# A change to a kernel

A Trainium2 kernel in raw Bass. Each change is traced through the code before it is run; then its result is given, and at the end why.

## The inputs

From the reference program:

~~~python
D_MODEL = 1024
BATCH = 1
SEQ = 1024
DEPTH = 1
DEC_BATCH = 8
DEC_SEQ = 4
PAST_LEN = 2048
PAGE_SIZE = 128
M_HEADS = 4
M_HEAD_DIM = D_MODEL // 8
D_A = M_HEADS * M_HEAD_DIM
CONV_W = 4
M_CHUNK = 128
N_HEADS = 8
HEAD_DIM = D_MODEL // 16
D_B = N_HEADS * HEAD_DIM
KV_GROUPS = 2
HEADS_PER_GROUP = N_HEADS // KV_GROUPS
KV_W = KV_GROUPS * HEAD_DIM
CMP_STRIDE = 16
CMP_BLOCK = 2 * CMP_STRIDE
SLC_BLOCK = 64
N_SELECT = 16
WINDOW = 512
Q_BLOCK = 128
D_FF = -(-8 * D_MODEL // (3 * 256)) * 256
RMS_EPS = 1e-6
NEG = -1e30
BIG = 1e30
SIZES = (2 * D_A, D_A, D_A, M_HEADS, M_HEADS, D_B, KV_W, KV_W, KV_W, KV_W, KV_W, KV_W, 3 * N_HEADS, 2 * D_MODEL)
SPLITS = tuple(int(s) for s in np.cumsum(SIZES)[:-1])
D_IN = sum(SIZES)
kernel_name = "hybrid_mlstm_nsa_decoder_step"
~~~

The reference program's inputs, by name, type and shape:

~~~text
x_prompt: float32 [1, 1024, 1024]
x_sample: float32 [8, 4, 1024]
cache_k_cmp: float32 [1, 160, 128, 2, 64]
cache_v_cmp: float32 [1, 160, 128, 2, 64]
cache_k_slc: float32 [1, 160, 128, 2, 64]
cache_v_slc: float32 [1, 160, 128, 2, 64]
state_k_win: float32 [1, 8, 512, 2, 64]
state_v_win: float32 [1, 8, 512, 2, 64]
state_conv: float32 [1, 8, 3, 1024]
state_C: float32 [1, 8, 4, 128, 128]
state_n: float32 [1, 8, 4, 128]
state_m: float32 [1, 8, 4]
page_table: int32 [8, 16]
norm_mix: float32 [1, 1024]
w_in: float32 [1, 1024, 5408]
b_in: float32 [1, 5408]
conv_w: float32 [1, 4, 1024]
conv_b: float32 [1, 1024]
cmp_pos_k: float32 [1, 32, 64]
cmp_pos_v: float32 [1, 32, 64]
cmp_proj_k: float32 [1, 64, 64]
cmp_proj_v: float32 [1, 64, 64]
m_norm: float32 [1, 512]
w_a: float32 [1, 512, 1024]
w_b: float32 [1, 512, 1024]
w_o: float32 [1, 1024, 1024]
norm_ffn: float32 [1, 1024]
w_ffn_in: float32 [1, 1024, 5632]
w_ffn_out: float32 [1, 2816, 1024]
norm_final: float32 [1024]
~~~

## The kernel

This version passes the check below. Parts that the changes do not touch are left out, as marked.

~~~python
import math
from contextlib import ExitStack
import numpy as np
import concourse.bass as bass
from concourse import mybir
F32 = mybir.dt.float32
I32 = mybir.dt.int32
F32R = mybir.dt.float32r
U32 = mybir.dt.uint32
ALU = mybir.AluOpType
ACT = mybir.ActivationFunctionType
AX = mybir.AxisListType
P = 128
DM = 1024
KD = DM // P
SEQ = 1024
NB, NT = 8, 4
NS_TOK = NB * NT
TOK = SEQ + NS_TOK
QT = SEQ // P
TT = QT + 1
PAST, PAGE = 2048, 128
MH, MD = 4, 128
# ... lines 24 to 26 left out
HG = NH // NG
# ... lines 28 to 31 left out
NBLK = PAST // SBLK + 1
WIN = 512
DFF = 2816
FT = DFF // P
# ... lines 36 to 51 left out
    def __init__(self, eng, sem, start=0):
        self.eng, self.sem, self.n = eng, sem, start
# ... lines 54 to 93 left out
        off = spare
# ... lines 95 to 101 left out
        self.s_x = [k.sem(f"cmp_strides_loaded{i}") for i in range(2)]
# ... lines 103 to 109 left out
        for half in range(2):
# ... lines 111 to 114 left out
        for kv, src in enumerate((k.cmp_proj_k, k.cmp_proj_v)):
# ... lines 116 to 135 left out
        for half in range(2):
# ... lines 137 to 140 left out
        for kv, src in enumerate((k.o_k_cmp, k.o_v_cmp)):
# ... lines 142 to 150 left out
        for half in range(2):
# ... lines 152 to 158 left out
        for level, half in enumerate((8, 4, 2)):
# ... lines 160 to 205 left out
class ChunkGates:
# ... lines 207 to 244 left out
    def take_tokens(self, act, group, src):
        for which, col in enumerate((0, 32)):
            dst = self.token[:, which, :, 4 * group:4 * group + 4].rearrange("p h c -> p c h")
# ... lines 248 to 332 left out
    def store(self, sp):
        k = self.k
        sp.wait_ge(self.s_args, 2)
        sp.dma_start(k.o_m[0][0], self.m_end[:, :, QT - 1]).then_inc(self.s_stored, 16)
        sp.dma_start(k.o_m[1][0].rearrange("b h -> h b"), self.m_s1[:]).then_inc(self.s_stored, 16)
# ... lines 338 to 353 left out
    def take_columns(self, dve):
# ... lines 355 to 357 left out
        dst = k.gate_cols[:, 0:QT, :, :].rearrange("p c q h -> p q h c")
# ... lines 359 to 368 left out
        src = self.spread[0:NS_TOK, :].rearrange("p (q x) -> p q x", q=4)[:, :, 0:MH]
# ... lines 370 to 388 left out
def stage_project(k):
    nc, ps = k.nc, k.ps
    KB, NRAW, NSPLIT, LEAD = 4, 2, 3, 2
    PER = KD // KB
# ... lines 393 to 395 left out
    NJ = len(feats)
    NBK = NJ * PER
# ... lines 398 to 402 left out
    square, square_d = (k.at(f"x_square_{e}", k.ROWS_OFF + (TT + i) * DM * 4, [P, DM]) for i, e in enumerate(("act", "dve")))
# ... lines 404 to 407 left out
    off = k.RING_OFF
# ... lines 409 to 415 left out
    tmp = [k.at(f"feat_tmp{i}", k.AQ_OFF + i * TOK * 4, [P, TOK]) for i in range(2)]
# ... lines 417 to 420 left out
    off = k.AT_OFF + 2 * TOK * 4
# ... lines 422 to 436 left out
    s_x = [k.sem(f"x_loaded{i}") for i in range(3)]
    s_clear, s_rows, s_rows_t = k.sem("rows_cleared"), k.sem("rows_loaded"), k.sem("rows_turned")
    s_const, s_ss, s_ssd = k.sem("constants"), k.sem("sum_squares_act"), k.sem("sum_squares_dve")
# ... lines 440 to 442 left out
    s_xt, s_xh, s_xl, s_xout = k.sem("norm_x_turned"), k.sem("hT_h_ready"), k.sem("hT_l_ready"), k.hT_stored
    s_raw = [k.sem(f"fm_raw_full{i}") for i in range(NRAW)]
    s_wh, s_wl, s_used = k.sem("fm_w_h"), k.sem("fm_w_l"), k.sem("fm_block_used")
# ... lines 446 to 481 left out
    with nc.Block() as block:
        @block.sync
        def _(sp):
# ... lines 485 to 493 left out
            def store(j):
                kind = feats[j][0]
                r = rows_of.index(kind)
                sp.wait_ge(s_ft_out, 3 * (j + 1))
                rows = staged[r][:] if r < 4 else k.rows[:, :, (R_VS, R_VW)[r - 4]:(R_VS, R_VW)[r - 4] + GD]
                o_p, o_s = {"kc": k.o_k_cmp, "vc": k.o_v_cmp, "ks": k.o_k_slc, "vs": k.o_v_slc, "kw": k.o_k_win,
                            "vw": k.o_v_win}[kind]
                rest = s_staged if r < 4 else s_store
                done = s_cmp_rows if kind in ("kc", "vc") else rest
                t0 = QT // 2 if kind in ("kw", "vw") else 0
                sp.dma_start(o_p[0, 0].rearrange("(t p) g d -> p t (g d)", p=P), rows[:, t0:QT, :]).then_inc(done, 16)
                if t0:
                    for b in range(NB):
                        dst = o_s[0, b, WIN - NT:].rearrange("t g d -> t (g d)")
                        sp.dma_start(dst, rows[NT * b:NT * (b + 1), QT, :]).then_inc(rest, 16)
                else:
                    sp.dma_start(o_s[0].rearrange("b t g d -> (b t) (g d)"), rows[0:NS_TOK, QT, :]).then_inc(rest, 16)
# ... lines 511 to 517 left out
            for n in range(NRAW, NBK):
# ... lines 519 to 522 left out
                if NBK - 24 <= n < NBK - 8 and n % 2 == 0:
                    part, kd = (n - NBK + 24) // 8, (n - NBK + 24) % 8
# ... lines 525 to 579 left out
        def _(act):
# ... lines 581 to 703 left out
            for n in range(NBK + 4):
                j, half = n // PER, n % PER
# ... lines 706 to 727 left out
        def _(dve):
# ... lines 729 to 734 left out
            def mean(lot):
                a, b = X_LOTS[lot]
                dve.wait_ge(s_ss, (1, 3, 5)[lot])
                dve.wait_ge(s_ssd, (1, 2, 4)[lot])
                dve.tensor_scalar(k.rstd_x[:, a:b], k.ss_x[:, a:b], 1.0 / DM, EPS, ALU.mult, ALU.add).then_inc(s_mean, 1)
            def rstd(lot):
                a, b = X_LOTS[lot]
                dve.wait_ge(s_root, lot + 1)
                dve.reciprocal(k.rstd_x[:, a:b], k.rstd_x[:, a:b]).then_inc(s_rstd, 1)
                dve.wait_ge(s_rstd, lot + 1)
# ... lines 745 to 808 left out
            for n in range(NBK):
                j, half = n // PER, n % PER
# ... lines 811 to 837 left out
        def _(pe):
# ... lines 839 to 883 left out
            for n in range(NBK):
                j, half, kt0 = n // PER, n % PER, n % PER * KB
# ... lines 886 to 919 left out
def stage_mlstm(k):
    nc, ps = k.nc, k.ps
    V1 = MD + 1
    def first_queries(pool):
        src = k.aq[:, :, 0:P]
# ... lines 925 to 932 left out
    off = k.SPARE_OFF
# ... lines 934 to 945 left out
    off = k.WORK_OFF
# ... lines 947 to 954 left out
    den, r, tmp, shift = (work(f"ln_{name}", [P, TT, MH]) for name in ("den", "r", "tmp", "shift"))
# ... lines 956 to 1005 left out
    with nc.Block() as block:
# ... lines 1007 to 1246 left out
        def _(dve):
# ... lines 1248 to 1250 left out
            def scaled_queries(c):
# ... lines 1252 to 1255 left out
                else:
                    dve.wait_ge(s_zero, 5)
                    for h in range(MH):
                        dst = q_b[:, h, :].rearrange("p (b x) -> p b x", b=NB)[:, :, 0:NT]
# ... lines 1260 to 1352 left out
class SampleTables:
    def __init__(self, k):
        self.half, self.wa = NB // 2, WIN // P
        self.rows = NH * NT
        off = k.KT_OFF
# ... lines 1358 to 1367 left out
        self.before = k.at("block_before", off, [P, NBLK, NBLK])
        off += NBLK * NBLK * 4
        assert off <= k.CMP_OFF
        off = k.ROWS_OFF
# ... lines 1372 to 1382 left out
        self.tmp, self.tmp2 = col("row_tmp", 32), col("row_tmp2", 32)
# ... lines 1384 to 1436 left out
    def fill_bias(self, dve, link):
        tmp, tmp2 = self.tmp, self.tmp2
# ... lines 1439 to 1448 left out
def stage_nsa_prompt(k):
    nc, ps = k.nc, k.ps
# ... lines 1451 to 1455 left out
    off = k.CMP_END
# ... lines 1457 to 1465 left out
    part = k.at("out_part", off, [P, HG * P])
    off += HG * P * 4
    assert off <= k.TOP
    off = k.ATTN_OFF
# ... lines 1470 to 1523 left out
    with nc.Block() as block:
# ... lines 1525 to 1683 left out
        def _(dve):
# ... lines 1685 to 1689 left out
            def biased_slc(u):
# ... lines 1691 to 1696 left out
                two = ps[:, 0:2, :].rearrange("p a n -> p (a n)")
                dve.tensor_tensor_reduce(s_buf[u % NS][:, 0:keys], two[:, 0:keys], k.dist[:, SEQ - keys:SEQ], -SLOPES[h],
                                         -3 * NEG, ALU.add, ALU.min, top[:, u % NS, 0:1]).then_inc(s_ta, 1)
            def biased_win_cmp(u):
# ... lines 1701 to 1705 left out
                two = ps[:, 2:4, :].rearrange("p a n -> p (a n)")
# ... lines 1707 to 1767 left out
def stage_nsa_samples(k):
    nc, ps = k.nc, k.ps
    HALF = NB // 2
    R = NH * NT
# ... lines 1772 to 1776 left out
    q_pad, new_bias, same, token_of, rel_c, before, rel = (t.q_pad, t.new_bias, t.same, t.token_of, t.rel_c, t.before,
                                                           t.rel)
    slope, head_hot, win_mask = t.slope, t.head_hot, t.win_mask
    GT = 512
    assert 2 * KD * GT * 4 <= k.ROWS_OFF - k.HT_OFF
    KB, NW, NBLOCK = 4, 2, 4 * KD
# ... lines 1783 to 1787 left out
    off = k.QK_OFF
    score = k.at("sample_scores", off, [P, CMP + P])
    off += (CMP + P) * 4
    NX = 4
# ... lines 1792 to 1825 left out
    part, imp, rank = col("block_part", NBLK), col("importance", NBLK), col("block_rank", NBLK)
# ... lines 1827 to 1835 left out
    s_x = [t.s_rows0] + [k.sem(f"sample_rows_loaded{i}") for i in range(1, NX)]
# ... lines 1837 to 1845 left out
    KLOTS = (STRIDE + WA) // 4
# ... lines 1847 to 1873 left out
    with nc.Block() as block:
# ... lines 1875 to 2070 left out
        def evacuate(eng, copy, which, h, n):
# ... lines 2072 to 2082 left out
            if n < HALF * KLOTS:
# ... lines 2084 to 2087 left out
                dst = kt[:, c * 512:(c + 1) * 512] if c < KLOTS - 1 else ktw[:]
# ... lines 2089 to 2141 left out
        def _(dve):
# ... lines 2143 to 2145 left out
            for h in range(2):
# ... lines 2147 to 2210 left out
                for g in range(NG):
# ... lines 2212 to 2214 left out
                    dst = k.bT[rows, :, t0:t0 + HALF * NT].rearrange("p i (b t) -> p b i t", b=HALF)
                    ins = dve.tensor_copy(dst, src)
                ins.then_inc(s_out, 1)
class Back:
    KB = 4
    NRAW, NSPLIT, LEAD = 5, 3, 2
    GT = 512
    GH = (TOK - GT) // 2
    HT = TOK // 2
    HC = HT // 2
# ... lines 2225 to 2230 stand in the diff
    def __init__(self, k):
        self.k = k
        KB, HT, HC = self.KB, self.HT, self.HC
        nc = k.nc
        R = k.ROWS_OFF
# ... lines 2236 to 2242 left out
        assert k.VA_OFF + 2 * act_bytes <= k.AT_OFF
        W = R
        M = W + 45632
        tile_bytes, cell = HT * 4, 14 * HC * 4
# ... lines 2247 to 2254 stand in the diff
        rings = [(first_half + 2 * cell, "merge"), (W + 14336, "o")]
        assert rings[0][0] + self.NSPLIT * 4096 <= k.TOP - half
        self.w_h = [k.at(f"{n}_w_h{i}", off + i * 4096, [P, KB, P], F32R) for off, n in rings for i in range(self.NSPLIT)]
        self.w_l = [k.at(f"{n}_w_l{i}", off + i * 4096 + 2048, [P, KB, P], F32R) for off, n in rings
                    for i in range(self.NSPLIT)]
        off = k.SPARE2_OFF
        self.sig = [k.at(f"merge_sigmoid{i}", off + i * TOK * 4, [P, TOK]) for i in range(2)]
        self.tmp = k.at("merge_product", off + 2 * TOK * 4, [P, 4, HC])
        assert off + 3 * TOK * 4 <= k.HB_OFF
# ... lines 2264 to 2270 stand in the diff
        assert off + 8448 + 5120 <= k.HT_OFF and off + 12672 + 32 <= k.HT_OFF
        raw_at = [W + 6144, W + 26624]
        self.f_raw = [k.at(f"ffn_raw{i}", raw_at[i], [P, 2, KD, P]) for i in range(self.FRAW)]
        self.f_down = [k.at(f"ffn_down_raw{i}", raw_at[i], [P, 4, 4 * P]) for i in range(self.FRAW)]
        sums_at = (W, W + 2048, W + 4096, W + 38912)
# ... lines 2276 to 2279 left out
        self.rows = k.at("ffn_act_rows", W + 40960, [P, 2, 2, HC])
        assert W + 40960 + 4224 <= M
        self.mix = [k.at(f"mixed{i}", M + i * cell, [P, 7, 2, HC]) for i in range(8)]
        self.mix_r = [k.at(f"mixed_parts{i}", M + i * cell, [P, 7, 2, HC], F32R) for i in range(8)]
# ... lines 2284 to 2291 stand in the diff
        self.NM = len(blocks)
        self.tiles = [j // 2 + KB * (j % 2) for j in range(KD)]
        for hf in range(2):
            for f in self.tiles:
                blocks += [("o", 0, f), ("o", KB, f)]
        self.blocks, self.NBK = blocks, len(blocks)
        self.ends = [src in "ab" or kt0 == KB for src, kt0, _ in blocks]
        n_dma, self.full_at, self.raw_slot, self.raw_before = [0] * self.NRAW, [], [], []
        for n, (src, _, _) in enumerate(blocks):
# ... lines 2301 to 2314 left out
        for hf, groups in enumerate((((0, 1, 2, 3), (4, 5, 6, 7)), ((0, 1, 2), (3, 4, 5), (6, 7)))):
# ... lines 2316 to 2322 left out
        self.slot_at = {(f, self.ORDER[i], h): n + 1 for n, (f, i, hs) in enumerate(slots) for h in hs}
        self.granule_done = [self.slot_at[f, self.ORDER[i], 1] for _, f, i, _, _ in granules[:self.n_in]]
# ... lines 2325 to 2332 left out
        self.s_h, self.s_l, self.s_used = k.sem("w_h_ready"), k.sem("w_l_ready"), k.sem("w_block_used")
        self.s_xh, self.s_xl = k.sem("operand_h_ready"), k.sem("operand_l_ready")
        self.s_early = [k.sem(f"early_gate_loaded{i}") for i in range(2)]
        self.s_sig, self.s_mul, self.s_y = k.sem("merge_sigmoids"), k.sem("merge_products"), k.sem("y_ready")
        self.s_x = [k.sem(f"x_rows_loaded{i}") for i in range(2)]
        self.s_xt, self.s_xt_copied, self.s_x1 = k.sem("x_turned"), k.sem("xT_copied"), k.sem("x1_ready")
        self.s_sq, self.s_ss, self.s_tot = k.sem("x1_squared"), k.sem("x1_summed"), k.sem("x1_totals")
        self.s_ms, self.s_root, self.s_rs = k.sem("x1_mean_squares"), k.sem("x1_roots"), k.sem("x1_rstd_ready")
        self.s_chain, self.s_gfin = k.sem("back_chain"), k.sem("norm_final_cols_loaded")
# ... lines 2342 to 2348 stand in the diff
                                                         k.sem("silu_rows_scaled"), k.sem("act_rows_ready"))
        self.s_stored = k.sem("act_rows_stored")
        self.s_ain = [k.sem(f"act_group_loaded{i}") for i in range(len(self.act_groups))]
        self.s_ah, self.s_al, self.s_dn, self.s_x2 = (k.sem("act_h_ready"), k.sem("act_l_ready"),
                                                      k.sem("down_column_done"), k.sem("x2_ready"))
        self.s_en, self.s_et, self.s_ec = k.sem("early_normed"), k.sem("early_turned"), k.sem("early_copied")
# ... lines 2355 to 2360 left out
    def half(self, t, hf):
        return t[:, hf * self.HT:(hf + 1) * self.HT]
    def two(self, t):
        return t.rearrange("p (c n) -> p c n", c=2)
    def cell(self, hf, kt):
# ... lines 2366 to 2370 left out
    def weights(self, g):
# ... lines 2372 to 2377 left out
        which, kt = {"p1": (0, 0), "p2": (0, self.KB), "p4": (1, self.KB)}[name]
        return raw[:, which, kt:kt + self.KB]
    def n_tiles(self, g):
        return len(self.granules[g][2]) if self.granules[g][0] == "out" else self.KB
    def wait_weights(self, eng, g):
# ... lines 2383 to 2389 stand in the diff
                return self.mix[c + kt - a][:, self.MIX[name]], n
    def weight_sum(self, eng, f, i):
        KB, KD_, load = self.KB, 2 * self.KB, f
        raw, s = self.f_raw[load % self.FRAW], self.sums
        a11, a12, a21, a22 = raw[:, 0, 0:KB], raw[:, 0, KB:KD_], raw[:, 1, 0:KB], raw[:, 1, KB:KD_]
        if i == 0:
            eng.wait_ge(self.s_fraw[load % self.FRAW], self.load_full[load])
# ... lines 2397 to 2406 stand in the diff
    KB, NRAW, NSPLIT, LEAD, NM, NBK = m.KB, m.NRAW, m.NSPLIT, m.LEAD, m.NM, m.NBK
    HT, HC, GT, AHEAD, NSLOT, FRAW = m.HT, m.HC, m.GT, m.AHEAD, m.NSLOT, m.FRAW
    NG_, NIN, NSL = len(m.granules), m.n_in, m.n_slots
    NLOAD = len(m.loads)
# ... lines 2411 to 2417 stand in the diff
        return t if d >= D_TURN and r == 0 and t < HT // XT else None
    with nc.Block() as block:
        @block.sync
        def _(sp):
# ... lines 2422 to 2426 left out
            def ffn_load(n):
# ... lines 2428 to 2434 left out
                full = m.s_fraw[n % FRAW]
# ... lines 2436 to 2444 left out
            def store(f, c):
                sp.wait_ge(m.s_act, 2 * f + (2 - c))
                sp.dma_start(m.act_copy[:, f, :, c, :].rearrange("h p n -> p h n"), m.rows[:, c]).then_inc(m.s_stored, 16)
            def act_load(n):
                hf, a, b, name, c = m.act_groups[n]
                sp.wait_ge(m.s_fused, m.slot_at[LAST, name, 1])
                sp.wait_ge(m.s_stored, 32 * min(b, FT) if hf == 0 else 32 * FT)
                for kt in range(a, b):
                    sp.dma_start(m.mix[c + kt - a][:, m.MIX[name]], m.act_copy[hf, kt]).then_inc(m.s_ain[n], 16)
            for n, (src, kt, f) in enumerate(m.blocks):
# ... lines 2455 to 2458 left out
                if m.raw_before[n] >= 0:
                    sp.wait_ge(m.s_l, m.raw_before[n] + 1)
                slot, full = m.raw[m.raw_slot[n]], m.s_raw[m.raw_slot[n]]
                cols = slice(f * P, (f + 1) * P)
                if src == "b":
                    for g in range(NG):
                        sp.dma_start(slot[g * HD:(g + 1) * HD], w_b[g, :, :, cols]).then_inc(full, 16)
                elif src == "a":
                    sp.dma_start(slot[:], w_a[:, :, cols]).then_inc(full, 16)
                elif src == "o":
                    sp.dma_start(slot[:], w_o[:, kt:kt + KB, cols]).then_inc(full, 16)
                else:
                    c = C_MRG + (src == "gate_b") * DM + f * P
# ... lines 2472 to 2497 stand in the diff
                if po >= 2 * KD:
# ... lines 2499 to 2505 stand in the diff
                    pool.dma_start(dst[:, 0:4, :], xp[0:512, cols].rearrange("(t p) d -> p t d", p=P)).then_inc(full, 16)
                    pool.dma_start(dst[0:16, 4, :], xp[512:528, cols]).then_inc(full, 16)
                else:
                    pool.dma_start(dst[:, 0:3, :], xp[528:912, cols].rearrange("(t p) d -> p t d", p=P)).then_inc(full, 16)
# ... lines 2510 to 2537 stand in the diff
                if n >= NBK:
                    return
                act.wait_ge(m.s_raw[m.raw_slot[n]], m.full_at[n])
                if n >= NSPLIT:
                    act.wait_ge(m.s_used, n - NSPLIT + 1)
                act.copy(m.w_h[m.split_slot(n)][:], m.raw[m.raw_slot[n]][:]).then_inc(m.s_h, 1)
            def early_gate(g):
                if g >= 2 * KD:
                    return
                f, part = g // 2, g % 2
                if f:
                    act.wait_ge(m.s_mul, g - 1)
                act.dma_start(m.sig[part][:, 0:GT], k.gate_copy[part * KD + f]).then_inc(m.s_early[part], 16)
# ... lines 2551 to 2555 left out
            for n, (src, _, f) in enumerate(m.blocks[:NM]):
# ... lines 2557 to 2560 left out
                if src.startswith("gate") and m.ends[n]:
                    part = int(src == "gate_b")
# ... lines 2563 to 2577 left out
            def square_tile(n):
                hf, f = n // KD, n % KD
                if hf < 2:
                    act.wait_ge(m.s_x1, n + 1)
                else:
                    act.wait_ge(m.s_x2, KD)
                if f == 0:
                    if hf:
                        act.wait_ge(m.s_tot, hf)
                elif f > 1:
                    act.wait_ge(m.s_ss, 7 * hf + f - 1)
                src = m.half(k.x1[:, m.tiles[f], :], hf % 2)
                act.activation(m.square[:] if f else m.ss[:], src, ACT.Square).then_inc(m.s_sq, 1)
            def root(n):
                rs = m.rs[:, :, n % 2, :]
                act.wait_ge(m.s_ms, n + 1)
                act.activation(rs, rs, ACT.Sqrt).then_inc(m.s_root, 1)
            def weighted(po):
# ... lines 2596 to 2603 stand in the diff
                col = k.c_norm_ffn + f
                act.activation(dst, m.two(m.half(k.x1[:, f, :], hf)), ACT.Copy, scale=k.cols[:, col:col + 1])\
                   .then_inc(m.s_gm, 1)
            def mixed_high(n, hf, kt, rows):
                c = m.cell(hf, kt)
                act.wait_ge(m.s_mix, n + 1)
                act.copy(m.mix_r[c][:, rows, 0, :], m.mix[c][:, rows, 1, :]).then_inc(m.s_mixh, 1)
            def granule_high(g):
                if g >= NG_:
                    return
                m.wait_weights(act, g)
                if g < NSLOT:
                    act.wait_ge(m.s_used, min(NBK, NBK - 2 + g))
                else:
                    act.wait_ge(m.s_fused, m.granule_done[g - NSLOT])
                nt = m.n_tiles(g)
                act.copy(m.f_h[g % NSLOT][:, 0:nt], m.weights(g)).then_inc(m.s_fh, 1)
            def act_high(a):
                if a >= NG_ - NIN:
                    return
# ... lines 2624 to 2631 stand in the diff
                bank = 4 * (f % 2) + 2 * int(name == "p5")
                if f:
                    if name == "p1":
# ... lines 2635 to 2639 left out
                elif name == "p6":
                    act.wait_ge(m.s_ss, 14)
# ... lines 2642 to 2647 left out
            for po in range(2 * KD):
# ... lines 2649 to 2663 left out
                if po and po % 2 == 0:
                    q = po // 2 - 1
                    mixed_high(q, q // KB, q % KB, slice(0, 7))
                if po == 2 * KD - 1:
                    granule_high(0)
                    granule_high(1)
# ... lines 2670 to 2679 stand in the diff
                    before, j, halves = m.slots[s - 1]
                    if j < 2:
# ... lines 2682 to 2687 stand in the diff
                    root(1)
                if i in (5, 6):
                    c = 6 - i
# ... lines 2691 to 2702 stand in the diff
                    root(2)
                t = early_turn(d - 1)
                if t is not None:
# ... lines 2706 to 2708 left out
                    act.copy(m.e_rows[t % 2][0:XT].rearrange("p (a n) -> p a n", a=2), ps[0:XT, 6:8, :]).then_inc(m.s_ec, 1)
# ... lines 2710 to 2714 left out
        def _(dve):
            link = Chain(dve, m.s_chain)
            def split(n):
# ... lines 2718 to 2721 left out
                dve.tensor_tensor(m.w_l[i][:], m.raw[m.raw_slot[n]][:], m.w_h[i][:].bitcast(F32), ALU.subtract)\
                   .then_inc(m.s_l, 1)
            def split_operand(src, h, l, kd, n):
                dve.wait_ge(m.s_xh, n + 1)
                dve.tensor_tensor(l[:, kd, :], src[:, kd, :], h[:, kd, :].bitcast(F32), ALU.subtract).then_inc(m.s_xl, 1)
            for n in range(LEAD):
                split(n)
            for kd in range(MH):
                split_operand(k.aT, m.a_h, m.a_l, kd, kd)
            for n, (src, _, f) in enumerate(m.blocks[:NM]):
                split(n + LEAD)
                if n == 0:
                    for kd in range(HG):
                        split_operand(k.bT, m.b_h, m.b_l, kd, MH + kd)
                if src in "ab":
                    part = int(src == "b")
                    dve.wait_ge(m.s_sig, 2 * f + part + 1)
                    dve.wait_ge(m.s_used, n + 1)
                    sig = m.sig[part][:].rearrange("p (c n) -> p c n", c=4)
                    if part == 0:
                        for hf in range(2):
                            ins = dve.tensor_tensor(m.two(m.y[hf][:, f, :]), sig[:, 2 * hf:2 * hf + 2], m.pair(4 + 2 * hf), ALU.mult)
                    else:
                        if f:
# ... lines 2746 to 2751 stand in the diff
            def rstd(n):
                rs = m.rs[:, :, n % 2, :]
                dve.wait_ge(m.s_root, n + 1)
                dve.reciprocal(rs, rs).then_inc(m.s_rs, 1)
            def mix_first(hf, kt):
                rows = m.mix[m.cell(hf, kt)][:, :, 1, :]
                dve.wait_ge(m.s_gm, KD * hf + 2 * kt + 1)
                return dve.tensor_tensor(rows[:, 1], rows[:, 3], rows[:, 0], ALU.subtract)
# ... lines 2760 to 2770 left out
            def granule_low(g):
                if g >= NG_:
                    return
                nt = m.n_tiles(g)
                dve.wait_ge(m.s_fh, g + 1)
                dve.tensor_tensor(m.f_l[g % NSLOT][:, 0:nt], m.weights(g), m.f_h[g % NSLOT][:, 0:nt].bitcast(F32),
                                  ALU.subtract).then_inc(m.s_fl, 1)
            def act_lower(a):
                if a >= NG_ - NIN:
# ... lines 2780 to 2786 stand in the diff
                if f == 0:
                    dve.wait_ge(m.s_rs, 2)
                dve.tensor_tensor(m.rows[:, c], m.rows[:, c], m.rs[:, c], ALU.mult).then_inc(m.s_gs, 1)
            def scale_silu(f, c):
                dve.wait_ge(m.s_silu, 2 * f + 2 - c)
                dve.tensor_tensor(m.rows[:, c], m.rows[:, c], m.rs[:, c], ALU.mult).then_inc(m.s_us, 1)
            def multiply(f, c):
# ... lines 2794 to 2796 left out
                    up = m.kept["p5"][:]
                else:
# ... lines 2799 to 2806 stand in the diff
                if po == KD + 1:
                    mean(0)
# ... lines 2809 to 2814 left out
                if po < KB:
                    for kd in (2 * po, 2 * po + 1):
                        split_operand(m.y[1], m.y_h[1], m.y_l[1], kd, MH + HG + KD + kd)
                if po % 2 and po > 2:
                    q = (po - 3) // 2
                    mixed_low(q, q // KB, q % KB, slice(0, 7))
# ... lines 2821 to 2839 stand in the diff
                X, Y = m.pair(bank), m.pair(bank + 2)
                if hs[-1] == 0:
# ... lines 2842 to 2844 left out
                if i == 4:
                    dve.wait_ge(m.s_keep, m.kept_at[f, "p6", 1])
                    dve.wait_ge(m.s_fused, s)
# ... lines 2848 to 2860 left out
                if i == 6:
                    dve.wait_ge(m.s_fused, s)
# ... lines 2863 to 2871 left out
                    scale_silu(f, 0)
            n_dn = 0
# ... lines 2874 to 2905 stand in the diff
            quarters = [(4 + c, slice(c * HC, (c + 1) * HC)) for c in range(4)]
            operand = {"gate_a": (k.h_b[0], k.h_b[1], 0), "gate_b": (k.h_b[0], k.h_b[1], 0), "a": (m.a_h, m.a_l, 0),
                       "b": (m.b_h, m.b_l, MH)}
            for n, (src, kt0, f) in enumerate(m.blocks[:NM]):
                gate = src.startswith("gate")
                if kt0 == 0:
                    if gate and (f or src == "gate_b"):
                        pe.wait_ge(m.s_sig, 2 * f + int(src == "gate_b"))
                    elif not gate and (f or src == "b"):
                        pe.wait_ge(m.s_mul, 2 * f + int(src == "b"))
                h, l, base = operand[src]
                pe.wait_ge(m.s_l, n + 1)
# ... lines 2918 to 2931 left out
            for po in range(2 * KD):
# ... lines 2933 to 2935 left out
                for part in range(2):
# ... lines 2937 to 2942 left out
                    pe.wait_ge(m.s_l, n + 1)
                    for kt in range(KB):
                        if po % KD == 0:
                            pe.wait_ge(m.s_xl, MH + HG + KD * hf + part * KB + kt + 1)
# ... lines 2947 to 2949 left out
                    mm.then_inc(m.s_used, 1)
                    if part == 0:
                        if po == 0:
                            pe.wait_ge(m.s_mul, 2 * KD)
                        else:
                            pe.wait_ge(m.s_xt_copied, po)
# ... lines 2956 to 2962 stand in the diff
                    totals(0)
            for s, (f, i, hs) in enumerate(m.slots):
                g, name = 7 * f + i, m.ORDER[i]
                w_h, w_l = m.f_h[g % NSLOT], m.f_l[g % NSLOT]
                bank = 4 * (f % 2) + 2 * int(name in ("p5", "p3", "p2"))
# ... lines 2968 to 2993 left out
                for kt in range(KB):
                    for j in range(3):
                        w, part = (w_l if j == 0 else w_h), int(j == 1)
# ... lines 2997 to 3001 left out
                mm.then_inc(m.s_fused, 1)
                if s == 7:
# ... lines 3004 to 3010 stand in the diff
                    for n3, (w, x) in enumerate(((m.f_l, h), (m.f_h, l), (m.f_h, h))):
                        for c in range(2):
                            mm = pe.matmul(ps[:, 2 * j + c, 0:HC], w[g % NSLOT][:, j, :], x[:, c, :],
                                           start=(kt == 0 and n3 == 0), stop=(kt == FT - 1 and n3 == 2))
# ... lines 3015 to 3017 left out
            pe.wait_ge(m.s_act, 2 * (FT - 1))
            for g in (NIN, NIN + 1):
                down(g, (0, 1))
            pe.wait_ge(m.s_act, 2 * FT)
            for g in (NIN, NIN + 1):
                down(g, (2, 3)).then_inc(m.s_fused, 1)
# ... lines 3024 to 3049 left out
def stage_final(k):
    nc, ps = k.nc, k.ps
    NX, T0 = TOK // XT, TOK // 2 // XT
    off = k.ROWS_OFF
    weight = k.at("final_weight", off, [P, DM])
    off += DM * 4
    square = k.at("final_square", off, [P, DM])
# ... lines 3057 to 3059 left out
    ss = k.at("final_square_sums", off, [P, NX])
    rs = k.at("final_rstd", off + 64, [P, NX])
    s_w, s_turn, s_ss, s_rs, s_y = (k.sem("final_weight_loaded"), k.sem("final_turned"), k.sem("final_ss"),
# ... lines 3063 to 3120 left out
class Kit:
# ... lines 3122 to 3124 left out
    def at(self, name, offset, shape, dtype=F32):
        return self.nc.alloc_sbuf_tensor_at(name, shape, dtype, offset=self.BASE + offset)
# ... lines 3127 to 3134 left out
    def sem(self, name):
        s = self.nc.alloc_semaphore(name)
        self.stage_sems.append(s)
        return s
# ... lines 3139 to 3143 left out
    ROWS_OFF = HT_OFF + KD * TOK * 4
    KT_OFF = ROWS_OFF + TT * R_END * 4
    VA_OFF = KT_OFF + 4 * TOK * 4
    AQ_OFF = VA_OFF + (TT * MH * (MD + 1) * 4 + 31) // 32 * 32
    AT_OFF = AQ_OFF + HG * TOK * 4
    QK_OFF = AT_OFF + MH * TOK * 4
# ... lines 3150 to 3154 left out
    TOP = 229376 - 16512 - 32
# ... lines 3156 to 3168 left out
        k.ps = ctx.enter_context(nc.psum_tensor("banks", [P, 8, 512], F32))
# ... lines 3170 to 3191 left out
        k.rows = k.at("token_rows", k.ROWS_OFF, [P, TT, R_END])
# ... lines 3193 to 3201 left out
        k.x1 = k.at("x1T", k.HT_OFF, [P, KD, TOK])
        k.rs = k.at("x1_rstd", k.SPARE2_OFF, [P, TOK])
# ... lines 3204 to 3235 left out
~~~

## The check

Each version is built for the chip and then run in the instruction-level simulator with its race detector on. The run must end, and the outputs must be finite and agree with the reference within bounds. A version can fail by a data race, a semaphore race, a deadlock, NaN or inf, wrong values, a read of memory that it has not written, or a refusal by the build. The simulator fills memory that was never written with NaN and refuses most reads of bytes that still belong to an earlier tile.

## Change 1, to the kernel above

~~~diff
--- before.py
+++ after.py
@@ -2225,6 +2225,7 @@
     NSLOT = 4
     AHEAD = NSLOT - 1
     FRAW = 2
+    NACT = 3
     ORDER = ("p1", "p5", "p6", "p3", "p7", "p2", "p4")
     MIX = {"p1": 0, "p5": 1, "p6": 2, "p3": 5, "p7": 3, "p2": 4, "p4": 6}
     SUMS = {"p5": 0, "p6": 1, "p3": 2, "p7": 3}
@@ -2247,8 +2248,8 @@
         half = KD * tile_bytes
         first_half = M + 4 * cell
         assert M + 8 * cell <= k.TOP
-        y_at = [(k.AT_OFF, k.QK_OFF, k.QK_OFF), (W + 26624, k.TOP - half, W + 26624 + half)]
-        assert y_at[1][2] + half == M + cell and M + cell <= k.AT_OFF and k.QK_OFF + half <= first_half
+        y_at = [(k.AT_OFF, k.QK_OFF + half, k.QK_OFF), (W + 26624, k.TOP - half, W + 26624 + half)]
+        assert y_at[1][2] + half == M + cell and M + cell <= k.AT_OFF and k.QK_OFF + 2 * half <= first_half + cell
         self.y_h = [k.at(f"y_h{i}", y_at[i][0], [P, KD, HT], F32R) for i in range(2)]
         self.y = [k.at(f"merged_yT{i}", y_at[i][1], [P, KD, HT]) for i in range(2)]
         self.y_l = [k.at(f"y_l{i}", y_at[i][2], [P, KD, HT], F32R) for i in range(2)]
@@ -2264,7 +2265,7 @@
         self.rs = k.at("x1_rstd_cols", off, [P, 2, 2, HC])
         self.ss = k.at("x1_square_sums", off + 4224, [P, HT])
         self.square = k.at("x1_square", off + 6336, [P, HT])
-        self.x_rows = k.at("x_rows", off + 8448, [P, 2, 5, P])
+        self.x_rows = [k.at(f"x_rows{i}", at, [P, 2, 5, P]) for i, at in enumerate((first_half + cell, off + 8448))]
         self.kept = {n: k.at(f"kept_{n}", off + at, [P, 2, HC]) for n, at in (("p1", 8448), ("p5", 10560), ("u2", 6336))}
         self.e_rows = [k.at(f"early_rows{i}", off + 4224 + i * DM * 4, [P, DM]) for i in range(2)]
         self.g_final = k.at("norm_final_cols", off + 12672, [P, KD])
@@ -2284,8 +2285,9 @@
         self.act_copy = nc.dram_tensor("act_copy", [2, FT, P, 2, HC], F32, kind="Internal").ap()
         self.act_groups = [(0, 0, 4, "p1", 0), (0, 4, 8, "p1", 4), (0, 8, 16, "p5", 0), (0, 16, FT - 1, "p6", 0),
                            (0, FT - 1, FT, "p6", FT - 17), (1, 0, 6, "p3", 2), (1, 6, 14, "p7", 0), (1, 14, FT, "p2", 0)]
-        ring_cells = [("p6", 6), ("p6", 7), ("p3", 0), ("p3", 1)]
-        self.a_ring = [[self.mix_r[c][:, self.MIX[name]] for name, c in ring_cells[2 * i:2 * i + 2]] for i in range(2)]
+        ring_cells = [("p6", 6), ("p6", 7), ("p3", 0), ("p3", 1), ("p4", 0), ("p4", 1)]
+        self.a_ring = [[self.mix_r[c][:, self.MIX[name]] for name, c in ring_cells[2 * i:2 * i + 2]]
+                       for i in range(self.NACT)]
         blocks = []
         for f in range(KD):
             blocks += [("gate_a", 0, f), ("gate_a", KB, f), ("a", 0, f), ("gate_b", 0, f), ("gate_b", KB, f), ("b", 0, f)]
@@ -2342,7 +2344,7 @@
         self.s_gm, self.s_mix, self.s_mixh, self.s_mixl = (k.sem("x1_weighted"), k.sem("tokens_mixed"), k.sem("mixed_h"),
                                                            k.sem("mixed_l"))
         self.s_fraw = [k.sem(f"ffn_raw_full{i}") for i in range(self.FRAW)]
-        self.s_sum = [k.sem("ffn_first_w_sums_ready"), k.sem("ffn_w_sums_ready")]
+        self.s_sum = k.sem("ffn_w_sums_ready")
         self.s_fh, self.s_fl, self.s_fused = k.sem("ffn_w_h_ready"), k.sem("ffn_w_l_ready"), k.sem("ffn_slot_done")
         self.s_keep, self.s_add = k.sem("products_kept"), k.sem("products_added")
         self.s_gs, self.s_silu, self.s_us, self.s_act = (k.sem("gate_rows_scaled"), k.sem("silu_done"),
@@ -2383,7 +2385,7 @@
         kind, f, i, kt, load = self.granules[g]
         eng.wait_ge(self.s_fraw[load % self.FRAW], self.load_full[load])
         if kind == "in" and self.ORDER[i] in self.SUMS:
-            eng.wait_ge(self.s_sum[f > 0], 4 * max(f - 1, 0) + self.SUMS[self.ORDER[i]] + 1)
+            eng.wait_ge(self.s_sum, 4 * f + self.SUMS[self.ORDER[i]] + 1)
     def act_column(self, hf, kt):
         for n, (h, a, b, name, c) in enumerate(self.act_groups):
             if h == hf and a <= kt < b:
@@ -2397,10 +2399,10 @@
         if f:
             eng.wait_ge(self.s_fl, self.low(f - 1, ("p5", "p6", "p3", "p7")[i]))
         if i in (1, 2):
-            eng.wait_ge(self.s_sum[f > 0], 4 * max(f - 1, 0) + i)
+            eng.wait_ge(self.s_sum, 4 * f + i)
         out, a, b, op = ((s[0], a21, a22, ALU.add), (s[1], s[0][:], a11, ALU.subtract), (s[2], a12, s[1][:], ALU.subtract),
                          (s[3], a11, a21, ALU.subtract))[i]
-        eng.tensor_tensor(out[:], a, b, op).then_inc(self.s_sum[f > 0], 1)
+        eng.tensor_tensor(out[:], a, b, op).then_inc(self.s_sum, 1)
 def stage_back(k):
     nc, ps = k.nc, k.ps
     m = Back(k)
@@ -2411,7 +2413,7 @@
     LAST_GATE = NM - 1
     LAST = FT - 1
     NGRP = 2
-    D_SQUARE, D_TOTAL, D_ROOT, D_NORM, D_TURN, TURN_STEP = 2, 13, 14, 18, 29, 5
+    D_SQUARE, D_TOTAL, D_ROOT, D_NORM, D_TURN, TURN_STEP = 2, 13, 14, 18, 35, 5
     D0 = NIN + NGRP * FT
     def early_turn(d):
         t, r = divmod(d - D_TURN, TURN_STEP)
@@ -2472,26 +2474,24 @@
                     sp.dma_start(slot[:], w_in[:, kt:kt + KB, c:c + P]).then_inc(full, 16)
             for n in range(1, NLOAD):
                 if n == FT + 1:
-                    for i in range(4):
-                        act_load(i)
+                    act_load(0)
+                    act_load(1)
                 ffn_load(n)
-                if 2 <= n <= FT + 1:
+                if 2 <= n <= FT:
                     for c in (1, 0):
                         store(n - 2, c)
                 if n == FT + 1:
+                    act_load(2)
+                    store(LAST, 1)
+                if n == FT + 2:
+                    store(LAST, 0)
+                    act_load(3)
                     act_load(4)
-                    for i in range(5, 8):
-                        act_load(i)
                     sp.dma_start(m.g_final[:], k.norm_final.rearrange("(k p) -> p k", p=P)).then_inc(m.s_gfin, 16)
+                if FT + 3 <= n < FT + 6:
+                    act_load(n - FT + 2)
         @block.gpsimd
         def _(pool):
-            for f in range(KD):
-                pool.wait_ge(m.s_mul, 2 * (f + 1))
-                for hf in range(2):
-                    y = m.y[hf][:, f, :]
-                    pool.tensor_tensor(m.two(y), m.two(y), m.tmp[:, 2 * hf:2 * hf + 2, :], ALU.add).then_inc(m.s_y, 1)
-            pool.wait_ge(m.s_y, 2 * KD)
-            pool.wait_ge(m.s_used, NM)
             xp = k.x_prompt[0]
             xs = k.x_sample.rearrange("b t d -> (b t) d")
             def rows(po):
@@ -2499,7 +2499,9 @@
                     return
                 hf, f = po // KD, m.tiles[po % KD]
                 cols = slice(f * P, (f + 1) * P)
-                dst, full = m.x_rows[:, po % 2], m.s_x[po % 2]
+                dst, full = m.x_rows[po >= 2][:, po % 2], m.s_x[po % 2]
+                if po == 2:
+                    pool.wait_ge(m.s_y, 2 * KD)
                 if po >= 2:
                     pool.wait_ge(m.s_xt, po - 1)
                 if hf == 0:
@@ -2510,28 +2512,8 @@
                     pool.dma_start(dst[0:112, 3, :], xp[912:SEQ, cols]).then_inc(full, 16)
                     pool.dma_start(dst[112:P, 3, :], xs[0:16, cols]).then_inc(full, 16)
                     pool.dma_start(dst[0:16, 4, :], xs[16:NS_TOK, cols]).then_inc(full, 16)
-            def add_square(n):
-                hf, f = n // KD, n % KD
-                if f == 0:
-                    return
-                pool.wait_ge(m.s_sq, n + 1)
-                if f > 1:
-                    pool.wait_ge(m.s_ss, 7 * hf + f - 1)
-                pool.tensor_tensor(m.ss[:], m.ss[:], m.square[:], ALU.add).then_inc(m.s_ss, 1)
-            rows(0)
-            rows(1)
             for po in range(2 * KD):
-                rows(po + 2)
-                if po:
-                    add_square(po - 1)
-            pool.wait_ge(m.s_l, NBK)
-            for i in range(4):
-                if i == 3:
-                    pool.wait_ge(m.s_used, NBK)
-                m.weight_sum(pool, 0, i)
-            add_square(2 * KD - 1)
-            for kd in range(KD):
-                add_square(2 * KD + kd)
+                rows(po)
         @block.scalar
         def _(act):
             def split(n):
@@ -2596,8 +2578,8 @@
                 hf, f = po // KD, m.tiles[po % KD]
                 c = m.cell(hf, f % KB)
                 act.wait_ge(m.s_x1, po + 1)
-                if hf == 0 and f % KB >= 2:
-                    act.wait_ge(m.s_xl, MH + HG + 2 * KD)
+                if hf == 0:
+                    act.wait_ge(m.s_xl, MH + HG + (2 * KD if f % KB >= 2 else KD))
                 elif hf:
                     act.wait_ge(m.s_used, NBK if f % KB == 3 else NM + 2 * KD)
                 dst = m.mix[c][:, 0:4:3, 1, :] if f < KB else m.mix[c][:, 4:6, 1, :]
@@ -2624,8 +2606,11 @@
                 _, hf, _, kt, _ = m.granules[NIN + a]
                 src, group = m.act_column(hf, kt)
                 act.wait_ge(m.s_ain[group], 16 * (m.act_groups[group][2] - m.act_groups[group][1]))
-                act.wait_ge(m.s_fused, m.granule_done[NIN + a - 2] if a >= 2 else m.slot_at[LAST, "p3", 1])
-                act.copy(m.a_ring[a % 2][0], src).then_inc(m.s_ah, 1)
+                if a >= m.NACT:
+                    act.wait_ge(m.s_fused, m.granule_done[NIN + a - m.NACT])
+                else:
+                    act.wait_ge(m.s_fused, m.slot_at[LAST, "p3" if a < 2 else "p4", 1])
+                act.copy(m.a_ring[a % m.NACT][0], src).then_inc(m.s_ah, 1)
             def keep(f, name, hs):
                 act.wait_ge(m.s_fused, m.slot_at[f, name, hs[-1]])
                 h = slice(hs[0], hs[-1] + 1)
@@ -2670,10 +2655,6 @@
             granule_high(2)
             weighted(2 * KD - 2)
             weighted(2 * KD - 1)
-            mixed_high(KD - 1, 1, KB - 1, slice(0, 2))
-            granule_high(3)
-            mixed_high(KD, 1, KB - 1, slice(2, 7))
-            square_tile(2 * KD - 1)
             for s, (f, i, hs) in enumerate(m.slots):
                 g = 7 * f + i
                 if s:
@@ -2682,6 +2663,13 @@
                         keep(before, m.ORDER[j], halves)
                     elif j == 2 and halves[-1] == 1:
                         keep(before, "p6", (0, 1))
+                if s == 1:
+                    granule_high(3)
+                    mixed_high(KD - 1, 1, KB - 1, slice(0, 2))
+                if s == 2:
+                    mixed_high(KD, 1, KB - 1, slice(2, 7))
+                if s == 3:
+                    square_tile(2 * KD - 1)
                 if hs[-1] == 1 and g:
                     granule_high(g + AHEAD)
                 if s == 8:
@@ -2691,12 +2679,12 @@
                     act.wait_ge(m.s_gs, 2 * f + (2 - c))
                     act.activation(m.rows[:, c], m.rows[:, c], ACT.Silu).then_inc(m.s_silu, 1)
                 if i == 6 and f == LAST:
-                    act_high(0)
-                    act_high(1)
+                    for a in range(m.NACT):
+                        act_high(a)
             for g in range(NIN, NG_):
                 d = g - D0
                 granule_high(g + AHEAD)
-                act_high(g - NIN + 2)
+                act_high(g - NIN + m.NACT)
                 if D_SQUARE <= d < D_SQUARE + KD:
                     square_tile(2 * KD + d - D_SQUARE)
                 if d == D_ROOT:
@@ -2746,6 +2734,22 @@
                             dve.wait_ge(m.s_y, 2 * f)
                         ins = dve.tensor_tensor(m.tmp[:], sig, m.banks(), ALU.mult)
                     ins.then_inc(m.s_mul, 1)
+                    if n == NM - 3:
+                        for kd in range(KD - 1):
+                            split_operand(m.y[0], m.y_h[0], m.y_l[0], kd, MH + HG + kd)
+                    if part:
+                        dve.wait_ge(m.s_mul, 2 * (f + 1))
+                        for hf in range(2):
+                            y = m.two(m.y[hf][:, f, :])
+                            dve.tensor_tensor(y, y, m.tmp[:, 2 * hf:2 * hf + 2, :], ALU.add).then_inc(m.s_y, 1)
+            def add_square(n):
+                hf, f = n // KD, n % KD
+                if f == 0:
+                    return
+                dve.wait_ge(m.s_sq, n + 1)
+                if f > 1:
+                    dve.wait_ge(m.s_ss, 7 * hf + f - 1)
+                dve.tensor_tensor(m.ss[:], m.ss[:], m.square[:], ALU.add).then_inc(m.s_ss, 1)
             def mean(n):
                 dve.wait_ge(m.s_tot, n + 1)
                 dve.tensor_scalar(m.rs[:, :, n % 2, :], m.pair(6), 1.0 / DM, EPS, ALU.mult, ALU.add).then_inc(m.s_ms, 1)
@@ -2780,7 +2784,7 @@
                     return
                 _, hf, _, kt, _ = m.granules[NIN + a]
                 dve.wait_ge(m.s_ah, a + 1)
-                h, l = m.a_ring[a % 2]
+                h, l = m.a_ring[a % m.NACT]
                 dve.tensor_tensor(l, m.act_column(hf, kt)[0], h.bitcast(F32), ALU.subtract).then_inc(m.s_al, 1)
             def scale_gate(f, c):
                 dve.wait_ge(m.s_add, 3 * f + (1 if c else 3))
@@ -2799,8 +2803,7 @@
                     dve.wait_ge(m.s_fused, m.slot_at[f, "p4", 1])
                     up = m.pair(4 * (f % 2))
                 dve.tensor_tensor(m.rows[:, c], m.rows[:, c], up, ALU.mult).then_inc(m.s_act, 1)
-            for kd in range(KD):
-                split_operand(m.y[0], m.y_h[0], m.y_l[0], kd, MH + HG + kd)
+            split_operand(m.y[0], m.y_h[0], m.y_l[0], KD - 1, MH + HG + KD - 1)
             for po in range(2 * KD):
                 hf, f = po // KD, m.tiles[po % KD]
                 n = NM + 2 * po
@@ -2821,19 +2824,28 @@
                 if po == KD + 3:
                     rstd(0)
                 if po == 2 * KD - 1:
+                    dve.wait_ge(m.s_l, NBK)
+                    m.weight_sum(dve, 0, 0)
+                    m.weight_sum(dve, 0, 1)
                     granule_low(0)
+                    m.weight_sum(dve, 0, 2)
                     granule_low(1)
+                if po:
+                    add_square(po - 1)
                 dve.wait_ge(m.s_used, n + 2)
                 dve.wait_ge(m.s_xt_copied, po + 1)
                 x1 = m.two(m.half(k.x1[:, f, :], hf))
                 dve.tensor_tensor(x1, x1, m.pair(2 * (po % 2)), ALU.add).then_inc(m.s_x1, 1)
+            mix_first(1, KB - 1).then_inc(m.s_mix, 1)
             granule_low(2)
-            mix_first(1, KB - 1).then_inc(m.s_mix, 1)
             dve.wait_ge(m.s_mix, KD)
             mix_rest(1, KB - 1)
+            granule_low(3)
             mixed_low(KD - 1, 1, KB - 1, slice(0, 2))
-            granule_low(3)
             mixed_low(KD, 1, KB - 1, slice(2, 7))
+            dve.wait_ge(m.s_used, NBK)
+            m.weight_sum(dve, 0, 3)
+            add_square(2 * KD - 1)
             for s, (f, i, hs) in enumerate(m.slots):
                 g = 7 * f + i
                 bank = 4 * (f % 2)
@@ -2874,32 +2886,37 @@
             for a in range(2):
                 act_lower(a)
             multiply(LAST, 0)
+            act_lower(2)
             for g in range(NIN, NG_):
                 _, hf, grp, kt, _ = m.granules[g]
                 d = g - D0
-                granule_low(g + AHEAD)
-                act_lower(g - NIN + 2)
-                if d == D_TOTAL:
-                    mean(2)
-                if d == D_ROOT + 1:
-                    rstd(2)
-                if D_NORM <= d < D_NORM + KD:
-                    if d == D_NORM:
-                        dve.wait_ge(m.s_gfin, 16)
-                        dve.wait_ge(m.s_rs, 3)
-                    x = m.two(m.half(k.x1[:, d - D_NORM, :], 0))
-                    kd = d - D_NORM
-                    dve.scalar_tensor_tensor(x, x, m.g_final[:, kd:kd + 1], m.rs[:, :, 0, :], ALU.mult, ALU.mult)\
-                       .then_inc(m.s_en, 1)
                 if kt == FT - 1:
                     for j, fo in enumerate(grp):
                         if j < len(grp) - 1:
                             n_dn += 1
                             dve.wait_ge(m.s_dn, n_dn)
                         else:
+                            granule_low(g + AHEAD)
                             dve.wait_ge(m.s_fused, m.granule_done[g])
                         x = m.two(m.half(k.x1[:, fo, :], hf))
                         dve.tensor_tensor(x, x, m.pair(2 * j), ALU.add).then_inc(m.s_x2, 1)
+                else:
+                    granule_low(g + AHEAD)
+                act_lower(g - NIN + m.NACT)
+                if D_SQUARE < d <= D_SQUARE + KD:
+                    add_square(2 * KD + d - D_SQUARE - 1)
+                if d == D_TOTAL:
+                    mean(2)
+                if d == D_ROOT + 1:
+                    rstd(2)
+                if d >= D_NORM and (d - D_NORM) % 2 == 0 and d < D_NORM + 2 * KD:
+                    kd = (d - D_NORM) // 2
+                    if kd == 0:
+                        dve.wait_ge(m.s_gfin, 16)
+                        dve.wait_ge(m.s_rs, 3)
+                    x = m.two(m.half(k.x1[:, kd, :], 0))
+                    dve.scalar_tensor_tensor(x, x, m.g_final[:, kd:kd + 1], m.rs[:, :, 0, :], ALU.mult, ALU.mult)\
+                       .then_inc(m.s_en, 1)
         @block.tensor
         def _(pe):
             gates = [(c, slice(c * m.GH, (c + 1) * m.GH)) for c in range(2)]
@@ -2956,7 +2973,7 @@
                         pe.wait_ge(m.s_x[po % 2], 32 * (po // 2 + 1) if hf == 0 else 32 * 4 + 64 * ((po - KD) // 2 + 1))
                         for t in range(5):
                             r = P if t < 4 else 16
-                            mm = pe.transpose(ps[:, 4 + t // 4, t % 4 * P:t % 4 * P + r], m.x_rows[0:r, po % 2, t, :],
+                            mm = pe.transpose(ps[:, 4 + t // 4, t % 4 * P:t % 4 * P + r], m.x_rows[po >= 2][0:r, po % 2, t, :],
                                               k.ident[0:r, 0:r])
                         mm.then_inc(m.s_xt, 1)
                 if po == KD:
@@ -3004,7 +3021,7 @@
                     totals(1)
             def down(g, js):
                 _, hf, grp, kt, _ = m.granules[g]
-                h, l = m.a_ring[(g - NIN) % 2]
+                h, l = m.a_ring[(g - NIN) % m.NACT]
                 pe.wait_ge(m.s_fl, g + 1)
                 pe.wait_ge(m.s_al, g - NIN + 1)
                 for j in js:
~~~

### Trace

1. Inventory, in diff order.
- NACT = 3.
- y_at[0]: y[0] moves from QK_OFF to QK_OFF + half. The assert is widened.
- x_rows becomes two tiles: one at first_half + cell, one at off + 8448.
- a_ring gains a third pair, p4 cells 0 and 1.
- s_sum becomes one semaphore, and its waits use 4 * f.
- D_TURN goes from 29 to 35.
- SP: act_load and store are re-spaced over n = FT+1 to FT+5.
- Pool: the y add, add_square and weight_sum leave, and rows(po) runs without the early waits.
- ACT: weighted waits on s_xl for all of half 0, act_high uses NACT, and granule_high(3), mixed_high and square_tile(15) move into slots 1 to 3.
- DVE: the split of y[0] tiles 0 to 6 moves into the merge loop under `n == NM - 3`, tile 7 stays behind it, and the y add, add_square and weight_sum arrive. The down loop is reordered.
- PE: x_rows is indexed by po >= 2, and a_ring by NACT.

2. Space of y[0]. half = 8 * 2112 = 16896 and cell = 14 * 264 * 4 = 14784. AT_OFF to QK_OFF is MH * TOK * 4 = 16896. So y_h[0] fills AT..QK, y_l[0] fills QK..QK+half, and y[0] follows up to QK + 2 * half, which the assert holds at or below first_half + cell. x_rows[0] starts there and takes 5120 of the 14784 bytes of cell 5, below the merge ring at first_half + 2 * cell. The places of b_h and b_l are left out, so overlap with them is not judged.

3. Is x_rows[0] safe with rows(0) and rows(1) issued at once? Pool writes it and signals s_x[0] and s_x[1] with 32 each, and PE waits for 32 before each transpose. The first writer of cell 5 in this stage's mixing is weighted(2), with f = tiles[2] = 1. It waits s_x1 >= 3, which needs s_xt_copied 3, hence transposes 0 and 1. Closed among the printed users.

4. rows(2) to x_rows[1] waits s_y >= 16 and s_xt >= 1. The last s_y follows the last s_mul, which waited s_used >= NM, so the merge operands are finished. rows(4) waits s_xt >= 3, so slot 0 was turned. The wait orders each reuse.

5. y add on DVE. For f = 0, part 1: tmp is written and s_mul reaches 2; `dve.wait_ge(m.s_mul, 2)` passes, and two adds bring s_y to 2. At f = 1, `dve.wait_ge(m.s_y, 2 * f)` is met. PE's wait on s_mul is fed before the add. Nothing circular here.

6. Does the moved split of y[0] run? The lines are
`if n == NM - 3:` and `for kd in range(KD - 1): split_operand(m.y[0], ...)`.
Their indentation is that of `ins.then_inc(m.s_mul, 1)`, inside `if src in "ab":`. The block list per f is gate_a, gate_a, a, gate_b, gate_b, b, so f covers n = 6f to 6f + 5 and NM = 48.
- First trip: "a" at n = 2, "b" at n = 5.
- Middle, f = 3: "a" at 20, "b" at 23.
- Last, f = 7: gate_a at 42 and 43, "a" at 44, gate_b at 45 and 46, "b" at 47.

NM - 3 = 45 is ("gate_b", 0, 7). `"gate_b" in "ab"` is a substring test and is False. The enclosing test admits only 44 and 47 in the last trip, so the condition never holds and seven splits are never emitted.

7. What does s_xl hold afterwards? MH = 4 and HG = 8 // 2 = 4. The aT and bT splits give 8. The line after the loop, `split_operand(m.y[0], ..., KD - 1, MH + HG + KD - 1)`, waits s_xh >= 16 and gives 9. The old loop over all eight tiles is removed, so nothing printed replaces tiles 0 to 6.

8. PE at po = 0 waits `m.s_xl, MH + HG + KD * hf + part * KB + kt + 1`: 9, 10, 11, 12 for part 0, then 13 to 16 for part 1. The 9 is met by tile 7's split, though y_l[0] tile 0 was never computed. DVE at po = 0 has `for kd in (2 * po, 2 * po + 1)` on y[1], which could make s_xl 11 at most. Behind them stands `dve.wait_ge(m.s_used, n + 2)` with n = 48, so it needs 50.

PE at kt = 3 of part 0 needs s_xl = 12, while block 48 has not incremented s_used. DVE increments s_xl again only at po = 1, behind its wait for 50. At the latest there, each waits on the other.

9. Could an unseen line rescue it? Lines 2809 to 2814 are left out. In the passing version all y[0] tiles were split before this loop, so they had no such split to do, and the diff does not touch them. Even past PE, the total would be 8 + 1 + 8 = 17, while weighted(4), with f = 2, waits s_xl for 8 + 16 = 24. That is never reached on any schedule.

10. Would another failure come first? The first matmuls on y_l[0] may read old bytes of that region, a matter of wrong values in PSUM. No writer of y_l tiles 0 to 2 exists to race with them. Earlier stages use QK_OFF (sample_scores lies there), but whether they fill all of it is not printed. Those partial sums never leave PSUM before the stall. The s_xl increments all come from DVE in order, so the count is not ambiguous between engines.

11. Remaining places, briefly. s_sum has one writer, DVE, with 4 * f + index + 1, which agrees with four sums per f. weight_sum(0, 3) waits s_used >= NBK before writing W + 38912, inside y_h[1]. The third a_ring pair is written after LAST p4, and no act group uses p4. Stores 21 are issued before act_load(4), which needs 704 = 32 * 22. act_load(5), (6) and (7) come from n = 25, 26 and 27. square_tile(15) at s == 3 depends on PE slots whose waits are partly left out, so that order is not judged.

12. Weighing: the skipped splits are certain from printed lines and strike at po = 0, ahead of the FFN and down changes. A stale read is possible just before, but it has no visible output. The forecast is that PE and DVE stop on s_xl and s_used, and the run should not end.

Verdict before the run: it deadlocks (chance of passing: 3 in 100).

### Result

The version read memory that it had not written, or went out of bounds.

~~~text
RuntimeError: Attempt to read data for sbuf tensor y_l0_11505 (id: 234) accessed memory that's potentially conflicting with
  - sample_scores_9668 (line 3143, 
~~~

## Trying a fix

Step 6 found it: no y[0] split is emitted for tiles 0 to 6. The message's y_l0 is that unwritten operand, read over sample_scores, whose line is 3143; the rest is cut. A repair needs an admitted block, and n = 47 also has s_used at 48.

~~~diff
--- before.py
+++ after.py
@@ -2735,5 +2735,5 @@
                         ins = dve.tensor_tensor(m.tmp[:], sig, m.banks(), ALU.mult)
                     ins.then_inc(m.s_mul, 1)
-                    if n == NM - 3:
+                    if n == NM - 1:
                         for kd in range(KD - 1):
                             split_operand(m.y[0], m.y_h[0], m.y_l[0], kd, MH + HG + kd)
~~~

Block 47 is source b, so tiles 0 to 6 are split and s_xl reaches 15 before tile 7 makes it 16. Their sums were finished by n = 41, and the wait for s_used 48 puts y_l[0] behind the merge matmuls. The risk is ACT: its y_h copies are left out, and a wait there for all sixteen s_y would close a circle, since the last two adds follow these splits. Copies paced per tile are likely. Chance of passing: 84 in 100.

The patched version passed the check.

The pass confirms the cause. ACT's waits before its y_h copies stand in left-out lines, so the pass shows only that they close no circle with the moved splits, not that they are paced per tile. The patched version was not run on a chip. The patch cures the fault and keeps the early splits. The last two s_y increments follow the seven splits. "A repair needs an admitted block" is false: the splits could also stand outside `if src in "ab":`.

## Why change 1 failed

The rule that decides the case is the checker's, stated in the check: most reads of bytes that still belong to an earlier tile are refused, and this matmul's was. The count is from the code: s_xl names no tile, so tile 7's increment from 8 to 9 meets the wait that PE makes for tile 0.

Before the change, `for kd in range(KD):` after the merge loop split all eight tiles in order, so each count stood for its own tile.

A chip would be harmed too, by the code: the matmul would take stale data, and then, not run, PE would stall on s_xl.

The trace in hindsight. Steps 6 and 7 found the cause. Step 8 noted that "y_l[0] tile 0 was never computed" and that the wait for 9 is met, yet followed only the counts. Step 10 went wrong: "may read old bytes of that region, a matter of wrong values in PSUM", dismissed because the sums never leave PSUM. By the check the read itself ends the run, before kt = 3 asks for 12. The kernel prints `score = k.at("sample_scores", off, [P, CMP + P])` at QK_OFF, which y_l[0] covers from its first byte. Whether earlier tiles fill the whole region did not matter: here the matmul's read of memory never written would fail the check as well. Step 12 repeated the error: it allowed for a stale read just before the stall, gave it no visible output and forecast the deadlock. The patched version changes only the block number of step 6's test, and its pass bears that step out.

To carry over. When producers are moved under a loop condition, evaluate the enclosing test at that trip. If a counting semaphore lets another tile's increment meet the wait, judge the first unwritten read before the later stall.
